# A change to a kernel

A Trainium2 kernel in raw Bass. Each change is traced through the code before it is run; then its result is given, and at the end why.

## The inputs

From the reference program:

~~~python
D_MODEL = 1024
BATCH = 1
SEQ = 256
DEPTH = 2
HEAD_DIM = 64
N_HEADS = D_MODEL // HEAD_DIM
N_MIXERS = 4
GROUP_HEADS = N_HEADS // N_MIXERS
GROUP_WIDTH = GROUP_HEADS * HEAD_DIM
D_FF = 4 * D_MODEL
NORM_EPS = 1e-6
Q_BLOCK = 128
NEG_INF = -1e30
FORCE = 1e30
TINY = 1e-30
N_BUCKETS = 32
MAX_DISTANCE = 128
N_BIAS_HEADS = 3 * GROUP_HEADS
MOBA_BLOCK = 256
MOBA_TOPK = 3
MOBA_Q_CHUNK = 64
NSA_KV_DIM = HEAD_DIM
CMP_LEN = 32
CMP_STRIDE = 16
CMP_HIDDEN = 256
SLC_LEN = 64
SLC_TOPN = 4
WINDOW = 512
DIFF_HALF = HEAD_DIM // 2
SPLIT_SIZES = ((GROUP_WIDTH,) * 3
               + (GROUP_WIDTH,) * 3
               + (GROUP_WIDTH,)
               + (NSA_KV_DIM,) * 6
               + (3 * GROUP_HEADS,)
               + (GROUP_WIDTH,) * 3)
D_IN = sum(SPLIT_SIZES)
GRID_W = 64
CTX_LEN = 256
N_MIXERS_2 = 3
CHUNK = 64
EPS = 1e-6
ALPHA = (2 * DEPTH) ** 0.25
BETA = (8 * DEPTH) ** -0.25
M_INNER = 2 * D_MODEL
M_HEADS = 4
M_DV = M_INNER // M_HEADS
M_DQK = M_DV // 2
def setup_inputs(seed=0):
    out = dict(first_inputs(seed))
    for name, value in second_inputs(seed + 1).items():
        if name != "x":
            out[name + "_2"] = value
    return out
def setup_inputs(seed=0):
    import zlib
    import numpy as np
    out = dict(_drawn_inputs(seed))
    spreads = {}
    factors = {'cmp_pos_k': 8.0,
     'cmp_pos_v': 3.117,
     'diff_lambda': 3.555,
     'ada_b_2': 5.054,
     'ffn_conv_b_2': 8.0,
     'm_conv_b_2': 8.0,
     'm_w_gates_2': 3.162,
     'm_norm_g_2': 8.0,
     'a_w_dq_2': 8.0,
     'a_q_norm_2': 8.0,
     'a_w_uq_2': 8.0,
     'a_w_dkv_2': 3.552,
     'a_kv_norm_2': 8.0,
     'a_w_out_2': 3.721}
    for name, (base, spread) in spreads.items():
        noise = np.random.default_rng([zlib.crc32(name.encode()), seed]).standard_normal(out[name].shape)
        drawn = base * np.exp(spread * noise) if base else spread * noise
        out[name] = jnp.asarray(drawn.astype(out[name].dtype))
    for name, factor in factors.items():
        out[name] = (out[name] * factor).astype(out[name].dtype)
    return out
~~~

## The kernel

This version passes the check below. Parts that the changes do not touch are left out, as marked.

~~~python
import math
from contextlib import ExitStack
import numpy as np
import concourse.bass as bass
from concourse import mybir
P = 128
F32 = mybir.dt.float32
ALU = mybir.AluOpType
ACT = mybir.ActivationFunctionType
AX = mybir.AxisListType.X
D = 1024
KD = D // P
T = 256
T2 = 2 * T
LAT = T
# ... lines 16 to 20 left out
SLOT = 2048
R = 2
BANKS = 8
# ... lines 24 to 38 left out
AH = 8
# ... lines 40 to 50 left out
class Tickets(Plan):
# ... lines 52 to 54 left out
    def add(self, name, count=1):
        while self.n % BANKS in self.held:
            first = self.held[self.n % BANKS]
            self.turns_of[first] = self.turns_of.get(first, 1) + 1
# ... lines 59 to 68 left out
    def turns(self, name, i=0):
        return self.turns_of.get(self.at[name] + i, 1)
# ... lines 71 to 96 left out
FR = mybir.dt.float32r
# ... lines 98 to 145 left out
class Group:
    def __init__(self, name, tickets, K, T_, src, natural=False, fresh=None, pair=False, gain=None):
        self.fresh, self.pair, self.gain = fresh, pair, gain
        self.name, self.tickets, self.K, self.T, self.src, self.natural = name, tickets, K, T_, src, natural
        across = tickets // (T_ // P) * 4 if natural else tickets
        self.kc = next(c for c in (8, 4, 2) if c * across <= SLOT // P)
        self.slots = -(-K // self.kc)
class Stream:
# ... lines 154 to 160 left out
    def group(self, *a, **kw):
        g = Group(*a, **kw)
        self.g[g.name] = g
        g.w0, g.s0, g.q0 = self.n, len(self.split), self.q
# ... lines 165 to 167 left out
        for j in range(g.slots):
            rows = min(g.kc, g.K - j * g.kc)
            self.split.append((g.w0 + j, g.q0 + j * g.kc + rows - 1, -(-2 * rows // g.kc)))
# ... lines 171 to 180 left out
def stream_plan():
# ... lines 182 to 203 left out
    w.group("a_ukv", AH, 2, T2, "ckv")
# ... lines 205 to 207 left out
    w.group("a_out", 8, AH, T, "aoT")
# ... lines 209 to 212 left out
def ticket_plan():
# ... lines 214 to 216 left out
    for l in range(DEPTH):
# ... lines 218 to 227 left out
        for p in range(NP + 2):
# ... lines 229 to 231 left out
            if p == CMP_AT:
                n.add(("kc", l))
# ... lines 234 to 292 left out
    n.add("a_ukv", AH)
# ... lines 294 to 297 left out
    for i in range(2 * AH + 4):
# ... lines 299 to 302 left out
        if i < 2 * AH and i % 2 == 0 and i != 2:
            n.add(("aS", i))
            n.add(("aS", i + 1))
        if 0 <= i - 2 < 2 * AH:
            n.add(("aPT", i - 2))
        if i >= 4 and i % 2 == 0 and (i - 4) // 2 < AH:
            n.add(("aO", (i - 4) // 2))
    n.add("a_out", 8)
# ... lines 311 to 322 left out
N = ticket_plan()
def W(name, i=0):
    return ST.w[name] + i
def G(*name):
    return ST.g[name if len(name) > 1 else name[0]]
class Count:
    def __init__(self):
        self.n = {}
    def __call__(self, sem, more=1):
        self.n[id(sem)] = self.n.get(id(sem), 0) + more
        return self.n[id(sem)]
def build(nc, tokens, stream, side, params, params1, consts, onehot, out, scratch):
    with ExitStack() as ctx:
        def sb(name, shape):
            return ctx.enter_context(nc.sbuf_tensor(name, shape, F32))
        def sem(name):
            return ctx.enter_context(nc.semaphore(name))
        bank = [ctx.enter_context(nc.psum_tensor(f"bank{i}", [P, 512], F32)) for i in range(BANKS)]
        ring = sb("ring", [P, R, SLOT])
        ws = ctx.enter_context(nc.sbuf_tensor("ws", [P, 2, 2, SLOT], FR))
# ... lines 343 to 346 left out
        slot_done = sem("slot_done")
        x_high = sem("input_high_ready")
        x_done = sem("input_split")
        chunk_done = sem("chunk_multiplied")
        bank_full = [sem(f"bank_full{i}") for i in range(BANKS)]
        bank_free = [sem(f"bank_free{i}") for i in range(BANKS)]
# ... lines 353 to 376 left out
        for name, n in (("qk", 16 * T), ("x2", 2 * T), ("x3", 512), ("vn", 6 * T), ("vsw", 280), ("mixed", KD * T),
                        ("act", 32 * T), ("bias", 12 * 384), ("cbias", 128), ("hid", 64), ("hrow", 4 * 128), ("hidg", 64), ("lamp", 64), ("kc", 32), ("vc", 64),
# ... lines 379 to 395 left out
        kcT = region(o("kc"), (16,))
# ... lines 397 to 407 left out
        side_slots = region(o("act"), (SIDE, SLOT))
        late_slots = region(o("qk"), (2, SLOT))
# ... lines 410 to 429 left out
        gate_weights = region(o("v"), (SLOT,))
# ... lines 431 to 443 left out
        for name, n in (("ckv", 2 * T2), ("cq", 3 * T), ("kr", T2), ("rt", 2 * T), ("kn", AH * T2), ("v", 4 * D), ("qn", AH * T),
                        ("qr", AH * T), ("oT", AH * T), ("ap", 4 * T2), ("apt", 2 * 4 * T), ("ast", 16 * 4),
# ... lines 446 to 452 left out
        kn = region(o("kn"), (AH, T2))
        av = region(o("v"), (4, D))
        qn = region(o("qn"), (AH, T))
        qr = region(o("qr"), (AH, T))
        aoT = region(o("oT"), (AH, T))
# ... lines 458 to 518 left out
        def ps(n, lo=0, hi=512):
            return bank[n % BANKS][:, lo:hi]
# ... lines 521 to 530 left out
        def split_x(q, i):
            return xs[:, i, ST.chunks[q][3] * T:ST.chunks[q][3] * T + ST.chunks[q][0].T]
# ... lines 533 to 541 left out
        def chunk_end(q):
            g, k, raised = ST.chunks[q][:3]
            if k < g.K - 1:
                return chunk_done, raised
            n = place(g, g.tickets - 1)[0]
            return bank_full[n % BANKS], n // BANKS + N.turns_of.get(n, 1)
# ... lines 548 to 551 left out
        def _(sp):
# ... lines 553 to 564 left out
            def load(w):
                sp.wait_ge(slot_done, w - R + 1)
# ... lines 567 to 576 left out
            def load_span(first, end):
                if end - first >= R:
                    with sp.Fori(0, (end - first) // R) as turn:
                        for i in range(R):
                            sp.wait_ge(slot_done, turn * R + (first + i - R + 1))
# ... lines 582 to 631 left out
        def _(pe):
            seen = Count()
            mm = nc.tensor.matmul
            def slot(w, kc):
                n = SLOT // kc
                return ring[:, w % R, 0:kc * n].rearrange("p (k n) -> p k n", k=kc)
            def side_weights(l, j, kc):
                pe.wait_ge(side_full[side_at(j)], 16 * (SIDE_A // SIDE * l + j // SIDE + 1))
                return side_slots[:, side_at(j), :].rearrange("p (k n) -> p k n", k=kc)
            def linear(g, first=0, end=None):
                N0 = N(g.name)
                for k in range(first, g.K if end is None else end):
                    w, j, q = g.w0 + k // g.kc, k % g.kc, g.q0 + k
                    if j == 0:
                        pe.wait_ge(slot_done, w + 1)
                    pe.wait_ge(x_done, q + 1)
                    cols = SLOT // g.kc
                    a = [ws[:, (g.s0 + k // g.kc) % 2, i, j * cols:(j + 1) * cols] for i in range(2)]
                    x = [split_x(q, i) for i in range(2)]
                    for p in range(g.tickets):
                        n, c = place(g, p)
                        if k == 0 and c == 0:
                            if n >= BANKS:
                                pe.wait_ge(bank_free[n % BANKS], n // BANKS)
                        for i, (wi, xi) in enumerate(((0, 0), (0, 1), (1, 0))):
                            first, last = k == i == c == 0, k == g.K - 1 and i == 2 and (c > 0 or not g.pair)
                            if not g.natural:
                                ins = mm(ps(n, c, c + g.T), a[wi][:, p * P:(p + 1) * P], x[xi], start=first, stop=last)
                            else:
                                nh = g.tickets // (g.T // P)
                                width = 396 if nh == 2 and g.T == T and p % 2 else 512
                                ins = mm(ps(n, 0, width), x[xi][:, (p // nh) * P:(p // nh + 1) * P],
                                         a[wi][:, (p % nh) * 512:(p % nh) * 512 + width], start=first, stop=last)
                        if k == g.K - 1:
                            if c or not g.pair:
# ... lines 667 to 672 stand in the diff
                n_part = N(("part", i))
                def piece(p, k):
                    a = [ws[:, (g.s0 + k // g.kc) % 2, j, (k % g.kc) * cols + p * P:(k % g.kc) * cols + p * P + P] for j in range(2)]
                    x = [split_x(g.q0 + k, j) for j in range(2)]
                    mm(ps(N0 + p, 0, g.T), a[0], x[0], start=False, stop=False)
                    mm(ps(N0 + p, 0, g.T), a[0], x[1], start=False, stop=False)
                    return mm(ps(N0 + p, 0, g.T), a[1], x[0], start=False, stop=k == g.K - 1)
                def sums(p):
                    pe.wait_ge(sq_ready, seen(sq_ready, 2))
                    if p == 0:
                        pe.wait_ge(bank_free[n_part % BANKS], n_part // BANKS)
                    for c in range(4):
                        src = (xT, sq2)[c % 2][:, p + c // 2, lo:]
                        ins = mm(bank[n_part % BANKS][32 * c:32 * c + 32, 0:g.T], ones[:, 0:32], src,
                                 start=p == 0, stop=p == KD - 2)
                    return ins
                pe.wait_ge(slot_done, w + 1)
                pe.wait_ge(x_done, g.q0 + k0 + 1)
                for p in range(3):
                    piece(p, k0)
                pe.wait_ge(x_done, g.q0 + k0 + 2)
                for p in range(KD):
                    if p >= 3:
                        ins = piece(p, k0)
                        if p == KD - 1:
                            ins.then_inc(chunk_done, 1)
                    n = N0 + p
                    piece(p, k0 + 1).then_inc(bank_full[n % BANKS], 1)
                    if p == 4:
                        sums(0)
                    if p == 6:
                        sums(2)
                sums(4)
                sums(6).then_inc(bank_full[n_part % BANKS], 1)
                pe.wait_ge(bank_free[n_part % BANKS], n_part // BANKS + 1)
                for j, name in enumerate(("mean", "var")):
                    n = N((name, i))
                    pe.wait_ge(bank_free[n % BANKS], n // BANKS)
                    mm(ps(n, 0, g.T), con[:, CON("sums") + j:CON("sums") + j + 1].to_broadcast([P, P]), psum[:, 0:g.T],
                       start=True, stop=True).then_inc(bank_full[n % BANKS], 1)
            def summed_linear(name, i, lo):
                g = G(*name)
                linear(g, 0, g.K - 2)
                summed_tail(g, i, lo)
            def keep_warm(n, at, cols, count):
                if n >= BANKS:
                    pe.wait_ge(bank_free[n % BANKS], n // BANKS)
                for _ in range(count):
                    mm(ps(n, at, at + cols), ones, con[:, 0:cols], start=True, stop=True)
            def sum_squares(n, src, chunks, cols, stationary, by_chunk=False):
# ... lines 723 to 726 left out
                for k in range(chunks):
                    if by_chunk:
                        pe.wait_ge(sq_ready, seen(sq_ready))
                    ins = mm(ps(n, 0, cols), stationary, src(k), start=(k == 0), stop=(k == chunks - 1))
# ... lines 731 to 744 left out
            mm(bank[n % BANKS][0:12, :], par1[0:33, PAR1("table"):PAR1("table") + 12], oh, start=True, stop=True).then_inc(bank_full[n % BANKS], 1)
            keep_warm(N(("proj", 0, 0)), T, T, 5)
            def group_sums(i):
                n = N(("sq", i))
                pe.wait_ge(bank_free[n % BANKS], n // BANKS)
                for j in range(2):
                    pe.wait_ge(sq_ready, seen(sq_ready, 2))
                    for c in range(4):
                        ins = mm(bank[n % BANKS][32 * c:32 * c + 32, 0:T], ones[:, 0:32], act[:, 4 * j + c, :],
                                 start=(j == 0), stop=(j == 1))
                ins.then_inc(bank_full[n % BANKS], 1)
            def spread_sum(i):
# ... lines 757 to 760 left out
                mm(ps(n, 0, T), con[:, CON("sums") + 2:CON("sums") + 3].to_broadcast([P, P]), relu[:, 1, 0:T],
                   start=True, stop=True).then_inc(bank_full[n % BANKS], 1)
            for l in range(DEPTH):
                linear(G("proj", l, 0), 0, 3)
                group_sums(2 * l)
                linear(G("proj", l, 0), 3, 4)
                spread_sum(2 * l)
                linear(G("proj", l, 0), 4, 6)
# ... lines 769 to 771 left out
                for t in range(2):
                    ins = mm(ps(n, t, t + 1), stat[:, 0, t * P:(t + 1) * P], ident[:, 0:1], start=True, stop=True)
                ins.then_inc(bank_full[n % BANKS], 1)
                linear(G("proj", l, 0), 6)
                if l == 0:
                    pe.wait_ge(dma_con, 16)
                linear(G("proj", l, 1))
                linear(G("nat", l), 0, 6)
# ... lines 780 to 785 left out
                for j in range(16):
                    for i in range(4):
                        ins = mm(bank[n % BANKS][32 * i:32 * i + 16, 0:P], x3[:, i // 2, j, :], wd[i][:, j, :],
                                 start=(j == 0), stop=(j == 15))
                ins.then_inc(bank_full[n % BANKS], 1)
                def scores(p):
                    two = [(UNITS[i], N(("S", l, i))) for i in (2 * p, 2 * p + 1)]
                    if two[0][0]["kind"] == "cmp":
                        for n in (N(("kc", l)), N(("vc", l))):
# ... lines 795 to 797 left out
                    for t in range(2):
                        for u, n in two:
                            f = slice(u["r"], u["r"] + u["kk"])
                            rows_q = qk[f, u["q"], t * P:t * P + P]
                            if u["kind"] == "cmp":
                                ins = mm(ps(n, 16 * t, 16 * t + 16), rows_q, kcT[f, :], start=True, stop=True)
                            elif t == 0:
                                ins = mm(ps(n, 0, 128), rows_q, qk[f, u["k"], 0:128], start=True, stop=True)
                            else:
                                ins = mm(ps(n, 128, 384), rows_q, qk[f, u["k"], :], start=True, stop=True)
# ... lines 808 to 812 left out
                linear(G("nat", l), 6, 7)
# ... lines 814 to 820 left out
                linear(G("nat", l), 7)
                def ada_unit(name, u, wd):
# ... lines 823 to 825 left out
                    for k in range(KD):
                        c = 32 * (k % 4)
                        ins = mm(bank[n % BANKS][c:c + 32, 0:T], cs[:, k, 2 * ADA_B - 2 - 2 * u:2 * ADA_B + 30 - 2 * u], wd[:, k, :],
                                 start=(u == 0 and k < 4), stop=(u == ADA_B - 1 and k >= 4))
                    return ins
                def ada_turned(b):
# ... lines 832 to 834 left out
                    for g in range(2):
                        ins = mm(ps(n, 2 * ADA_B * g, 2 * ADA_B * (g + 1)), arow[:, g * P:(g + 1) * P],
# ... lines 837 to 846 left out
                for p in range(NP + 2):
                    if 0 < p < NP:
                        scores(p)
                    if p == CMP_AT:
                        pe.wait_ge(hid_ready, seen(hid_ready))
                        n = N(("kc", l))
                        pe.wait_ge(bank_free[n % BANKS], n // BANKS)
                        for j in range(2):
                            ins = mm(ps(n, 0, 16), par1_at(("w2k", l), 128 * j, 128), hidg[:, j, :],
# ... lines 856 to 859 left out
                        for j in range(2):
                            ins = mm(bank[n % BANKS][0:16, 0:64], hidg[:, 2 + j, :],
# ... lines 862 to 895 left out
                    if p >= 2:
# ... lines 897 to 903 left out
                        for t in range(2):
                            for u, pt in two:
                                ob = bank[n % BANKS][u["row"]:u["row"] + 64, :]
                                if u["kind"] == "cmp":
                                    if t == 0:
                                        mm(ob[:, 0:256], vc[0:16, :], pt[0:16, 0:256], start=first, stop=False)
# ... lines 910 to 914 left out
                                if t == 0:
                                    mm(ob[:, 0:256], v, pt[:, 0:256], start=first, stop=False)
                                else:
                                    ins = mm(ob[:, 128:256], v, pt[:, 256:384], start=False, stop=last)
                        if last:
                            ins.then_inc(bank_full[n % BANKS], N.turns(("O", l, p - 2)))
                linear(G("out", l), 0, 2)
# ... lines 922 to 925 left out
                mm(ps(n), halves, relu[:, 0, :], start=True, stop=True).then_inc(bank_full[n % BANKS], 1)
                linear(G("out", l), 2, 3)
                ada_turned(0)
                linear(G("out", l), 3)
                linear(G("up", l, 0), 0, 3)
                group_sums(2 * l + 1)
                linear(G("up", l, 0), 3, 4)
                spread_sum(2 * l + 1)
                seen(rstd_ready, 2)
                linear(G("up", l, 0), 4)
                for i in range(1, 4):
                    linear(G("up", l, i))
                done = 0
                for u, k in enumerate(ADA_LATE):
                    linear(G("down", l), done, k)
# ... lines 941 to 947 left out
                linear(G("down", l), done, 30)
                ada_turned(1)
                linear(G("down", l), 30)
# ... lines 951 to 955 left out
            for i in range(4):
                linear(G("m_up", i))
# ... lines 958 to 962 left out
            for k in range(MK):
                pe.wait_ge(silu_ready, seen(silu_ready))
                ins = mm(ps(n), wd[:, k, :], xc[:, k, :], start=(k == 0), stop=(k == MK - 1))
            ins.then_inc(bank_full[n % BANKS], 1)
            linear(G("m_v", 0))
# ... lines 968 to 974 left out
            for h in range(1, MH):
                linear(G("m_v", h))
            pe.wait_ge(bank_free[N("m_aT") % BANKS], N("m_aT") // BANKS + 1)
            for h in range(MH):
                for z in range(2):
# ... lines 980 to 983 left out
                    mm(ps(n), ident[f, r:r + 1].to_broadcast([32, P]), rows[f, 0, :], start=True, stop=True).then_inc(bank_full[n % BANKS], 1)
                linear(G("m_qk", h), 0, 4)
                if h:
# ... lines 987 to 990 left out
                    mm(ps(n), ones, mqk[:, 0, :], start=True, stop=True).then_inc(bank_full[n % BANKS], 1)
                linear(G("m_qk", h), 4)
                linear(G("m_og", h), 0, 1)
                for n in range(N(("m_qk", h)), N(("m_qk", h)) + 4):
                    pe.wait_ge(bank_free[n % BANKS], n // BANKS + 1)
                for st_ in range(4):
# ... lines 997 to 999 left out
                    for c in range(2):
                        ins = mm(ps(n, 0, T2 - T_AT[st_]), mqk[:, 2 + c, st_ * P:(st_ + 1) * P], mqk[:, c, T_AT[st_]:],
                                 start=(c == 0), stop=(c == 1))
                    ins.then_inc(bank_full[n % BANKS], 1)
                linear(G("m_og", h), 1, 3)
# ... lines 1005 to 1008 left out
                for st_ in range(4):
                    for z in range(2):
                        ins = mm(bank[n % BANKS][32 * z:32 * z + 32, T_AT[st_]:T2], con[:, CON("pick") + 63 - h:CON("pick") + 95 - h],
                                 mP[:, z, OFF[st_]:OFF[st_] + T2 - T_AT[st_]], start=(st_ == 0), stop=(st_ == 3))
                ins.then_inc(bank_full[n % BANKS], 1)
                linear(G("m_og", h), 3, 5)
                pe.wait_ge(rden_ready, seen(rden_ready))
                for z in range(2):
# ... lines 1017 to 1020 left out
                    mm(ps(n), ident[f, r:r + 1].to_broadcast([32, P]), rows[f, 2, :], start=True, stop=True).then_inc(bank_full[n % BANKS], 1)
                linear(G("m_og", h), 5)
                pe.wait_ge(W_ready, seen(W_ready))
                for e in range(4):
# ... lines 1025 to 1027 left out
                    for st_ in range(4):
                        ins = mm(ps(n, T_AT[st_], T2), mv[:, st_, h * T2 + e * P:h * T2 + (e + 1) * P],
                                 mP[:, 0, OFF[st_]:OFF[st_] + T2 - T_AT[st_]], start=(st_ == 0), stop=(st_ == 3))
                    ins.then_inc(bank_full[n % BANKS], 1)
            out_ = G("m_out")
            def out_piece(p, k):
                n, cols = N("m_out", p), SLOT // out_.kc
                if k == 0:
                    pe.wait_ge(bank_free[n % BANKS], n // BANKS)
                a = [ws[:, out_.s0 % 2, j, k * cols + p * P:k * cols + p * P + P] for j in range(2)]
                x = [split_x(out_.q0 + k, j) for j in range(2)]
                mm(ps(n), a[0], x[0], start=k == 0, stop=False)
                mm(ps(n), a[0], x[1], start=False, stop=False)
                return mm(ps(n), a[1], x[0], start=False, stop=False)
            pe.wait_ge(slot_done, out_.w0 + 1)
            pe.wait_ge(x_done, out_.q0 + 1)
# ... lines 1044 to 1047 left out
            pe.wait_ge(x_done, out_.q0 + 2)
            for p in range(KD):
                if p == 4:
                    out_piece(KD - 1, 0).then_inc(chunk_done, 1)
                ins = out_piece(p, 1)
            ins.then_inc(chunk_done, 1)
            linear(out_, 2, out_.K - 2)
            summed_tail(out_, 0, 0)
            def ffn(l):
                for i in range((NFF // 2, 6)[l]):
                    linear(G("ffn_in", l, i))
                summed_linear(("ffn_out", l), 2 * l + 1, (0, LAT)[l])
            keep_warm(N(("ffn_in", 0, 0)), T, T, 11)
            ffn(0)
            keep_warm(N("a_dkv"), T, T, 11)
            linear(G("a_dkv"))
            linear(G("a_dq"), 0, 6)
            sum_squares(N("a_kvn"), lambda k: cks[:, k, :], 2, T2, ones)
            linear(G("a_dq"), 6)
            keep_warm(N("a_ukv"), T, T, 6)
            linear(G("a_ukv"))
            sum_squares(N("a_qn"), lambda k: cks[:, k, 0:T], 3, T, ones)
            linear(G("a_v"))
            for i in range(2):
                linear(G("a_uq", i))
# ... lines 1073 to 1079 stand in the diff
                        pe.wait_ge(bank_free[N(name, h // 2) % BANKS], N.at_end(name, h // 2))
                    for t in range(2):
                        n = N(("aS", i + t))
                        pe.wait_ge(bank_free[n % BANKS], n // BANKS)
                        mm(ps(n), qn[:, h, t * P:(t + 1) * P], kn[:, h, :], start=True, stop=False)
                    for t in range(2):
                        n, f = N(("aS", i + t)), slice(64 * t, 64 * t + 64)
                        mm(ps(n), qr[f, h, t * P:(t + 1) * P], krope[f, :], start=False, stop=True).then_inc(bank_full[n % BANKS], 1)
                if 0 <= i - 2 < 2 * AH:
                    j = i - 2
                    n = N(("aPT", j))
                    pe.wait_ge(ap_ready, seen(ap_ready))
                    if n >= BANKS:
                        pe.wait_ge(bank_free[n % BANKS], n // BANKS)
# ... lines 1094 to 1099 stand in the diff
                    if n >= BANKS:
                        pe.wait_ge(bank_free[n % BANKS], n // BANKS)
                    pe.wait_ge(bank_free[N(("aPT", 2 * h)) % BANKS], N(("aPT", 2 * h)) // BANKS + 1)
                    pe.wait_ge(bank_free[N(("aPT", 2 * h + 1)) % BANKS], N(("aPT", 2 * h + 1)) // BANKS + 1)
# ... lines 1104 to 1110 stand in the diff
            for c in range(2):
                for t in range(2):
                    n = N("oT", 2 * c + t)
                    pe.wait_ge(bank_free[n % BANKS], n // BANKS)
                for k in range(4):
                    pe.wait_ge(ln_ready, 4 * c + k + 1)
                    for t in range(2):
                        n = N("oT", 2 * c + t)
                        ins = nc.tensor.transpose(ps(n, k * P, (k + 1) * P), xT[:, 4 * c + k, LAT + t * P:LAT + (t + 1) * P],
                                                  ident)
                        if k == 3:
                            ins.then_inc(bank_full[n % BANKS], 1)
        @block.scalar
        def _(act_):
            seen = Count()
            own = Count()
            do = nc.scalar.activation
            def exp_ln_tables():
                act_.preload_act_table_set("natural_log_exp_and_others")
            def silu_tables():
# ... lines 1131 to 1134 left out
            def weights_to(s_):
                while fed["w"] <= s_:
                    i = fed["w"]
                    w = ST.split[i][0]
                    act_.wait_ge(slot_full[w % R], 16 * (w // R + 1))
                    if i >= 2:
                        act_.wait_ge(*chunk_end(ST.split[i - 2][1]))
                    halves_in = ST.split[i][2]
                    for half in range(halves_in):
                        c = slice(half * SLOT // 2, (half + 1) * SLOT // 2)
                        do(ws[:, i % 2, 0, c], ring[:, w % R, c], ACT.Copy).then_inc(w_high, 2 // halves_in)
                    fed["w"] += 1
            def feed_to(q_, ahead=True):
                while fed["q"] <= q_:
                    q = fed["q"]
                    g, k, _, _, before = ST.chunks[q]
                    s_ = g.s0 + k // g.kc
                    weights_to(s_)
                    if g.src == "ffa":
                        act_.wait_ge(ffa_ready, NFF * g.name[1] + k + 1)
                    elif g.fresh is not None:
                        act_.wait_ge(h_ready, KD * g.fresh + k + 1)
                    elif g.name in x_from:
                        n = N(x_from[g.name]) + k // 2
                        act_.wait_ge(bank_free[n % BANKS], n // BANKS + 1)
                    elif g.src == "act":
                        act_.wait_ge(act_ready, 16 * g.name[1] + k // 2 + 1)
                    if before is not None:
                        act_.wait_ge(*chunk_end(before))
                    if g.gain:
                        do(split_x(q, 0), source(g, k), ACT.Identity, scale=par_at(g.gain, k)).then_inc(x_high, 1)
                    else:
                        do(split_x(q, 0), source(g, k), ACT.Copy).then_inc(x_high, 1)
                    fed["q"] += 1
                    if ahead and (k % g.kc == 1 or k == g.K - 1) and follows(s_):
                        weights_to(s_ + 1)
# ... lines 1171 to 1187 left out
            def rstd(n, cols, count):
                act_.wait_ge(bank_full[n % BANKS], n // BANKS + 1)
                do(stat[:, 1, 0:cols], ps(n, 0, cols), ACT.Ln, bias=eps[:, :], scale=1.0 / count).then_inc(bank_free[n % BANKS], 1)
                act_.wait_ge(bank_free[n % BANKS], n // BANKS + 1)
                do(stat[:, 0, 0:cols], stat[:, 1, 0:cols], ACT.Exp, scale=-0.5).then_inc(rstd_ready, 1)
            for l in range(DEPTH):
                g = G("proj", l, 0)
                if l == 0:
                    for j in range(4):
                        pair_squares("xT", j)
                    weights_to(0)
# ... lines 1199 to 1252 left out
                for p in range(NP + 2):
                    if p == CMP_AT:
                        n = N(("kc", l))
# ... lines 1256 to 1294 left out
                    if l == 0 and 1 <= p <= 2:
                        for j in (2 * p - 2, 2 * p - 1):
                            n = N(("xC", j))
                            act_.wait_ge(bank_full[n % BANKS], n // BANKS + 1)
                            do(xT[:, 2 * j:2 * j + 2, 0:LAT], ps(n).rearrange("p (a b) -> p a b", a=2), ACT.Copy
# ... lines 1300 to 1310 left out
                weights_to(G("out", l).s0 + 1)
# ... lines 1312 to 1352 left out
            def centre_tap(dst, n, cols, w, b):
                return do(dst, ps(n, 0, cols), ACT.Identity, scale=w[:, 1:2], bias=b)
# ... lines 1355 to 1401 left out
            for h in range(MH):
# ... lines 1403 to 1424 left out
                if h < MH - 1:
                    weights_to(G("m_qk", h + 1).s0 + 1)
                else:
                    act_.wait_ge(hs_ready, 2 * MH - 2)
                    feed_to(G("m_out").q0 + 1, False)
                    weights_to(G("m_out").s0 + 1)
# ... lines 1431 to 1439 left out
            def layer_norm(i, lo, name, g=None):
                cols = T2 - lo
# ... lines 1442 to 1446 left out
                do(psum[:, 0:cols], ps(n, 0, cols), ACT.Copy).then_inc(bank_free[n % BANKS], 1)
                n = N(("mean", i))
                act_.wait_ge(bank_full[n % BANKS], n // BANKS + 1)
                do(stat[:, 1, 0:cols], ps(n, 0, cols), ACT.Square, scale=1.0 / D).then_inc(msq_ready, 1)
                act_.wait_ge(var_ready, i + 1)
                do(stat[:, 1, 0:cols], stat[:, 0, 0:cols], ACT.Ln).then_inc(act_own, 1)
                act_.wait_ge(act_own, own(act_own))
                do(stat[:, 0, 0:cols], stat[:, 1, 0:cols], ACT.Exp, scale=-0.5).then_inc(rstd_ready, 1)
# ... lines 1455 to 1511 left out
            weights_to(g.s0 + 1)
# ... lines 1513 to 1520 left out
            weights_to(up.s0)
# ... lines 1522 to 1531 left out
            for half in range(2):
                scale_residual(2, LAT, half)
            feed(up, 1)
            for h in range(AH):
# ... lines 1536 to 1545 left out
                    do(av[:, t, c * T2:(c + 1) * T2], ps(n), ACT.Copy).then_inc(bank_free[n % BANKS], 1)
            feed(G("a_uq", 0), 1)
            feed(G("a_uq", 1))
            for j in range(AH // 2):
                n = N(("a_uq", 1), j)
                act_.wait_ge(bank_full[n % BANKS], n // BANKS + 1)
                do(qn[:, 2 * j:2 * j + 2, :], pair_of(n), ACT.Copy).then_inc(bank_free[n % BANKS], 1)
            for i in range(2 * AH + 4):
                if i < 2 * AH:
                    n = N(("aS", i))
                    act_.wait_ge(amax_ready, seen(amax_ready))
                    do(ap_[:, i % 4, :], ps(n), ACT.Exp, bias=ast[:, i, 1:2], scale=A_SCALE,
                               accum_out=ast[:, i, 2:3]).then_inc(bank_free[n % BANKS], 1)
                if 0 <= i - 2 < 2 * AH:
                    j = i - 2
                    n = N(("aPT", j))
                    act_.wait_ge(bank_full[n % BANKS], n // BANKS + 1)
                    do(apt[:, (j // 2) % 2, :, (j % 2) * P:(j % 2 + 1) * P], ps(n).rearrange("p (a b) -> p a b", a=4),
                               ACT.Copy).then_inc(bank_free[n % BANKS], 1)
                if i >= 4 and i % 2 == 0 and (i - 4) // 2 < AH:
                    h = (i - 4) // 2
# ... lines 1567 to 1572 stand in the diff
            ffn(1, LAT)
            layer_norm(3, LAT, ("ffn_out", 1))
            for c in range(2):
                for t in range(2):
                    n = N("oT", 2 * c + t)
                    act_.wait_ge(bank_full[n % BANKS], n // BANKS + 1)
                    ins = do(osb[:, t, c * T2:(c + 1) * T2], ps(n), ACT.Copy)
                ins.then_inc(out_copied, 1)
        @block.vector
        def _(dve):
            seen = Count()
            own = Count()
            v = nc.vector
            stt = v.scalar_tensor_tensor
            fed = {"w": 0, "q": 0}
            def weights_to(s_):
                while fed["w"] <= s_:
                    i = fed["w"]
                    w = ST.split[i][0]
                    for half in range(ST.split[i][2]):
                        c = slice(half * SLOT // 2, (half + 1) * SLOT // 2)
                        dve.wait_ge(w_high, 2 * i + half + 1)
                        ins = v.tensor_tensor(ws[:, i % 2, 1, c], ring[:, w % R, c], ws[:, i % 2, 0, c].bitcast(F32), ALU.subtract)
                    ins.then_inc(slot_done, 1)
                    fed["w"] += 1
            def feed_to(q_, ahead=True):
                while fed["q"] <= q_:
                    q = fed["q"]
                    g, k, _, _, before = ST.chunks[q]
                    s_ = g.s0 + k // g.kc
                    weights_to(s_)
                    if g.src == "ffa":
                        dve.wait_ge(ffa_ready, NFF * g.name[1] + k + 1)
                    elif g.fresh is not None:
                        dve.wait_ge(h_ready, KD * g.fresh + k + 1)
                    elif g.name in x_from:
                        n = N(x_from[g.name]) + k // 2
                        dve.wait_ge(bank_free[n % BANKS], n // BANKS + 1)
                    elif g.src == "act":
                        dve.wait_ge(act_ready, 16 * g.name[1] + k // 2 + 1)
                    dve.wait_ge(x_high, q + 1)
                    if g.gain:
                        stt(split_x(q, 1), source(g, k), par_at(g.gain, k), split_x(q, 0).bitcast(F32),
                            ALU.mult, ALU.subtract).then_inc(x_done, 1)
                    else:
                        v.tensor_tensor(split_x(q, 1), source(g, k), split_x(q, 0).bitcast(F32),
                                        ALU.subtract).then_inc(x_done, 1)
                    fed["q"] += 1
                    if ahead and (k % g.kc == 1 or k == g.K - 1) and follows(s_):
                        weights_to(s_ + 1)
# ... lines 1623 to 1649 left out
            weights_to(0)
            dve.wait_ge(dma_head, 16)
            for l in range(DEPTH):
# ... lines 1653 to 1759 left out
                for p in range(NP + 1):
                    if 0 < p < NP:
                        logits(p)
                    if p >= 1:
# ... lines 1764 to 1775 left out
                        else:
# ... lines 1777 to 1796 left out
                            if u.get("c"):
# ... lines 1798 to 1815 left out
                weights_to(G("out", l).s0 + 1)
# ... lines 1817 to 1859 left out
            for k in range(KD):
                stt(xT[:, k, LAT:], xT[:, k, LAT:], par_at("g_final", k), stat[:, 0, 0:T], ALU.mult, ALU.mult
# ... lines 1862 to 1925 left out
            for h in range(MH):
# ... lines 1927 to 1997 left out
                for e in range(4):
                    if e == 1:
                        weights_to(nxt.s0 + 1)
# ... lines 2001 to 2034 left out
            def layer_norm(i, lo, g=None):
                n, cols = N(("mean", i)), T2 - lo
                def centre(k):
                    return stt(xT[:, k, lo:], ps(n, 0, cols), -1.0 / D, xT[:, k, lo:], ALU.mult, ALU.add).then_inc(centred_ready, 1)
# ... lines 2039 to 2041 left out
                stt(stat[:, 0, 0:cols], ps(m, 0, cols), 1.0 / D, stat[:, 1, 0:cols], ALU.mult, ALU.subtract
                    ).then_inc(bank_free[m % BANKS], 1)
                dve.wait_ge(bank_free[m % BANKS], m // BANKS + 1)
                v.tensor_scalar(stat[:, 0, 0:cols], stat[:, 0, 0:cols], 0.0, EPS, ALU.max, ALU.add).then_inc(var_ready, 1)
# ... lines 2046 to 2048 left out
                for k in range(KD):
                    dve.wait_ge(centred_ready, KD * i + k + 1)
                    v.tensor_tensor(xT[:, k, lo:], xT[:, k, lo:], stat[:, 0, 0:cols], ALU.mult).then_inc(z_ready, 1)
# ... lines 2052 to 2092 left out
            weights_to(g.s0 + 1)
# ... lines 2094 to 2097 left out
            def rotate(dst, n, lo):
# ... lines 2099 to 2101 left out
                for d, cols in dst:
                    ins = v.tensor_tensor(d, rt[0:64, 0, cols], rt[0:64, 1, cols], ALU.add)
# ... lines 2104 to 2109 left out
            weights_to(up.s0)
# ... lines 2111 to 2116 left out
            feed(up, 1)
            dve.wait_ge(rstd_ready, seen(rstd_ready))
            for k in range(3):
                ins = stt(cq[:, k, :], cq[:, k, :], par_at("q_norm", k), stat[:, 0, 0:T], ALU.mult, ALU.mult)
            ins.then_inc(ckn_ready, 1)
            dve.wait_ge(ckn_ready, own(ckn_ready))
            feed(G("a_v"), 1)
            feed(G("a_uq", 0), 1)
            feed_to(G("a_uq", 1).q0 + 2, False)
            def rotate_head(h):
                j, c = h // 2, h % 2 * T
                n = N(("a_uq", 0), j)
                dve.wait_ge(bank_full[n % BANKS], N.at_end(("a_uq", 0), j))
                ins = rotate([(qr[64 * t:64 * t + 64, h, t * P:t * P + P], slice(t * P, t * P + P)) for t in range(2)], n, c)
                if c == 0:
                    ins.then_inc(dve_own, 1)
                    dve.wait_ge(dve_own, own(dve_own))
                else:
                    ins.then_inc(bank_free[n % BANKS], N.turns(("a_uq", 0), j))
                    dve.wait_ge(bank_free[n % BANKS], N.at_end(("a_uq", 0), j))
# ... lines 2137 to 2144 stand in the diff
                    v.tensor_reduce(ast[:, i, 0:1], ps(n), AX, ALU.max, negate=True).then_inc(dve_own, 1)
                    dve.wait_ge(dve_own, own(dve_own))
                    v.tensor_scalar(ast[:, i, 1:2], ast[:, i, 0:1], A_SCALE, None, ALU.mult).then_inc(amax_ready, 1)
                if i:
                    j = i - 1
                    dve.wait_ge(bank_free[N(("aS", j)) % BANKS], N(("aS", j)) // BANKS + 1)
# ... lines 2151 to 2156 stand in the diff
            layer_norm(2, LAT, G("ffn_in", 1, 0))
            ffn(1, (1,))
            residual2(("ffn_out", 1), 1, 5, (1,), 3, 1, None)
            layer_norm(3, LAT)
def pack_constants():
    p = np.arange(P)[:, None]
    c = np.zeros((P, CON.n), np.float32)
    def put(name, a):
        c[:, CON(name):CON(name) + a.shape[1]] = a
    put("ident", np.eye(P))
    put("ones", np.ones((P, P)))
    keys = np.arange(T)[None, :]
    strict = np.where(np.concatenate([keys[:, :P] < p, keys < p + P], 1), 0.0, NEG)
    ends = 16 * np.arange(16)[None, :] + 31
    cmask = np.concatenate([(ends <= p + P * q) & (np.arange(16) < CMP_N) for q in range(2)], 1)
    keys = np.arange(P)[None, :]
    put("tri", np.concatenate([np.where(keys >= p, 0.0, -NEG), np.where(keys <= p, 0.0, -NEG)], 1))
    pick = np.zeros((P, 127))
    pick[:, 63] = 1
    put("pick", pick)
# ... lines 2177 to 2193 left out
def cols(v):
    return np.asarray(v).reshape(-1, P).T
def pack_params1(x, strict, cmask):
# ... lines 2197 to 2200 left out
    for l in range(DEPTH):
        pos = [np.asarray(x[k][l]).reshape(16, P).T for k in ("cmp_pos_k", "cmp_pos_v")]
        put(("pos", l), np.concatenate(pos, 1))
        put(("ada_b", l), np.repeat(cols(x["ada_b_2"][l]), 2, 1))
# ... lines 2205 to 2214 left out
def pack_params(x):
# ... lines 2216 to 2219 left out
    for l in range(DEPTH):
        put(("g_attn", l), cols(x["norm_attn"][l]))
        put(("g_mlp", l), cols(x["norm_mlp"][l]))
        put(("subln", l), np.tile(x["diff_subln"][l], 2)[:, None])
    put("g_final", cols(x["final_norm"]))
    for l in range(DEPTH):
        for i in range(2):
            put(("ln_g", l, i), cols(x["ln_g_2"][l][i]))
            put(("ln_b", l, i), cols(x["ln_b_2"][l][i]))
        put(("fconv_w", l), np.asarray(x["ffn_conv_w_2"][l]).reshape(3, NFF, P).transpose(2, 1, 0).reshape(P, -1))
        put(("fconv_b", l), cols(x["ffn_conv_b_2"][l]))
    conds = np.stack([cols(x["c_2"][0]), cols(x["c_ctx_2"])], 2)
    put("cond", conds.reshape(P, 16))
    put("mconv_w", np.asarray(x["m_conv_w_2"][0]).reshape(3, MK, P).transpose(2, 1, 0).reshape(P, -1))
    put("mconv_b", cols(x["m_conv_b_2"][0]))
# ... lines 2235 to 2239 left out
    put("m_norm", cols(x["m_norm_g_2"][0]))
    put("q_norm", cols(x["a_q_norm_2"][0]))
    put("kv_norm", cols(x["a_kv_norm_2"][0]))
    return a
def pack_stream(x):
    s = np.zeros((ST.n, P, SLOT), np.float32)
    side = np.zeros((DEPTH * SIDE_W + 1, P, SLOT), np.float32)
    def put(w, a, kc=None, s=s):
        k = a.shape[0] // P
        full = np.zeros((kc or k, P, SLOT // (kc or k)), np.float32)
        full[:k, :, :a.shape[1]] = a.reshape(k, P, a.shape[1])
        s[w] = full.transpose(1, 0, 2).reshape(P, SLOT)
    def group(name, *parts):
        g = ST.g[name]
        m = np.concatenate(parts, 1)
        for j in range(g.slots):
            rows = m[j * g.kc * P:(j + 1) * g.kc * P]
            put(g.w0 + j, rows, g.kc)
    for l in range(DEPTH):
# ... lines 2259 to 2261 left out
        kc, vc, ks, vs, kw, vw = (c(1792 + 64 * i, 64) for i in range(6))
        df = 2188
        group(("proj", l, 0), c(0, 512), c(768, 512))
        group(("proj", l, 1), c(1536, 256), c(df, 512), ks, kw, kc, vc)
# ... lines 2266 to 2300 left out
    a = np.asarray(x["a_w_ukv_2"][0]).reshape(2 * P, AH, 2, P)
    for i, name in enumerate(("a_ukv", "a_v")):
        group(name, a[:, :, i].reshape(2 * P, D))
    a = np.asarray(x["a_w_uq_2"][0]).reshape(3 * P, AH, 192)
# ... lines 2305 to 2307 left out
    group("a_out", np.asarray(x["a_w_out_2"][0]))
# ... lines 2309 to 2330 left out
~~~

## The check

Each version is built for the chip and then run in the instruction-level simulator with its race detector on. The run must end, and the outputs must be finite and agree with the reference within bounds. A version can fail by a data race, a semaphore race, a deadlock, NaN or inf, wrong values, a read of memory that it has not written, or a refusal by the build. The simulator fills memory that was never written with NaN and refuses most reads of bytes that still belong to an earlier tile.

## Change 1, to the kernel above

~~~diff
--- before.py
+++ after.py
@@ -667,6 +667,15 @@
                                 ins.then_inc(bank_full[n % BANKS], N.turns_of.get(n, 1))
                         elif p == g.tickets - 1:
                             ins.then_inc(chunk_done, 1)
+            def piece(g, p, k):
+                n, cols = N(g.name, p), SLOT // g.kc
+                if k == 0:
+                    pe.wait_ge(bank_free[n % BANKS], n // BANKS)
+                a = [ws[:, (g.s0 + k // g.kc) % 2, j, k % g.kc * cols + p * P:k % g.kc * cols + p * P + P] for j in range(2)]
+                x = [split_x(g.q0 + k, j) for j in range(2)]
+                mm(ps(n, 0, g.T), a[0], x[0], start=k == 0, stop=False)
+                mm(ps(n, 0, g.T), a[0], x[1], start=False, stop=False)
+                return mm(ps(n, 0, g.T), a[1], x[0], start=False, stop=False)
             def summed_tail(g, i, lo):
                 N0, k0 = N(g.name), g.K - 2
                 w, cols = g.w0 + k0 // g.kc, SLOT // g.kc
@@ -1073,7 +1082,11 @@
             pe.wait_ge(bank_free[N("a_dkv", 2) % BANKS], N("a_dkv", 2) // BANKS + 1)
             for n in range(N("a_v"), N("a_v", 8)):
                 pe.wait_ge(bank_free[n % BANKS], n // BANKS + 1)
+            out_ = G("a_out")
             for i in range(2 * AH + 4):
+                if i == 2 * AH:
+                    pe.wait_ge(slot_done, out_.w0 + 1)
+                    pe.wait_ge(x_done, out_.q0 + 2)
                 if i < 2 * AH and i % 2 == 0:
                     h = i // 2
                     for name in (("a_uq", 0), ("a_uq", 1)):
@@ -1094,6 +1107,11 @@
                     for t in range(4):
                         ins = nc.tensor.transpose(ps(n, t * P, (t + 1) * P), ap_[:, j % 4, t * P:(t + 1) * P], ident)
                     ins.then_inc(bank_full[n % BANKS], 1)
+                for p in {2 * AH: (0, 1), 2 * AH + 1: (2,)}.get(i, ()):
+                    piece(out_, p, 0)
+                if i == 2 * AH + 2:
+                    piece(out_, 0, 1)
+                    piece(out_, 1, 1)
                 if i >= 4 and i % 2 == 0 and (i - 4) // 2 < AH:
                     h = (i - 4) // 2
                     n = N(("aO", h))
@@ -1104,7 +1122,15 @@
                     for t in range(4):
                         ins = mm(ps(n, 0, T), av[:, t, h * P:(h + 1) * P], apt[:, h % 2, t, :], start=(t == 0), stop=(t == 3))
                     ins.then_inc(bank_full[n % BANKS], 1)
-            summed_linear(("a_out",), 2, LAT)
+            piece(out_, 2, 1)
+            for p in range(3, KD):
+                ins = piece(out_, p, 0)
+                if p == KD - 1:
+                    ins.then_inc(chunk_done, 1)
+                ins = piece(out_, p, 1)
+            ins.then_inc(chunk_done, 1)
+            linear(out_, 2, AH - 2)
+            summed_tail(out_, 2, LAT)
             keep_warm(N(("ffn_in", 1, 0)), T, T, 8)
             ffn(1)
             keep_warm(N("oT"), T, T, 12)
@@ -1567,6 +1593,11 @@
                     n = N(("aO", h))
                     act_.wait_ge(bank_full[n % BANKS], n // BANKS + 1)
                     do(aoT[:, h, :], ps(n, 0, T), ACT.Copy).then_inc(bank_free[n % BANKS], 1)
+                    if h in (3, 4):
+                        weights_to(G("a_out").s0 + h - 3)
+                    if h == 5:
+                        act_.wait_ge(bank_free[n % BANKS], n // BANKS + 1)
+                        feed_to(G("a_out").q0 + 3, False)
             act_.wait_ge(bank_free[N(("aO", AH - 1)) % BANKS], N(("aO", AH - 1)) // BANKS + 1)
             feed(G("a_out"))
             layer_norm(2, LAT, "a_out", G("ffn_in", 1, 0))
@@ -2137,8 +2168,8 @@
             for h in range(ROTATED_FIRST):
                 rotate_head(h)
             for i in range(2 * AH + 1):
-                if i == 6:
-                    weights_to(G("a_out").s0)
+                if i in (10, 13):
+                    weights_to(G("a_out").s0 + i // 12)
                 if i < 2 * AH:
                     n = N(("aS", i))
                     dve.wait_ge(bank_full[n % BANKS], n // BANKS + 1)
@@ -2151,6 +2182,9 @@
                     v.reciprocal(ast[:, j, 3:4], ast[:, j, 2:3]).then_inc(dve_own, 1)
                     dve.wait_ge(dve_own, own(dve_own))
                     v.tensor_scalar(ap_[:, j % 4, :], ap_[:, j % 4, :], ast[:, j, 3:4], None, ALU.mult).then_inc(ap_ready, 1)
+                if i == 2 * AH - 1:
+                    dve.wait_ge(bank_free[N(("aO", 3)) % BANKS], N(("aO", 3)) // BANKS + 1)
+                    feed_to(G("a_out").q0 + 3, False)
                 if 2 <= i < AH - ROTATED_FIRST + 2:
                     rotate_head(ROTATED_FIRST + i - 2)
             residual2("a_out", 1, 2, (1,), 2, 0, (1, 3))
~~~

### Trace

1. Hunks in order.
 - PE `piece(g, p, k)`: three matmuls into ticket `N(g.name, p)`, reading `ws` and `xs`, with a `bank_free` wait at k=0.
 - PE before the loop: `out_ = G("a_out")`. At i=16 there are waits `slot_done >= w0+1` and `x_done >= q0+2`.
 - PE inside the loop: pieces (0,0), (1,0) at i=16; (2,0) at i=17; (0,1), (1,1) at i=18.
 - PE after the loop: the remaining pieces, two `chunk_done` increments, `linear(out_, 2, 6)`, then `summed_tail`.
 - ACT: `weights_to(s0)` at h=3, `weights_to(s0+1)` at h=4, and at h=5 a wait plus `feed_to(q0+3, False)`.
 - DVE: `weights_to(s0)` moves from i=6 to i=10, `weights_to(s0+1)` is added at i=13, and at i=15 a wait on aO3 plus `feed_to(q0+3, False)`.

2. Shape of the group. `w.group("a_out", 8, AH, T, "aoT")` gives 8 tickets, K=8, T=256. `c * 8 <= 16` gives kc=2, so 4 slots with cols=1024. In `piece`, k=0 and k=1 both use `ws[:, s0 % 2]`, at offsets 0 and 1024, plus p*128. The largest end is 1024+896+128=2048, inside SLOT. These are the same addresses and the same hi·hi, hi·lo, lo·hi products as `linear`.

3. Does an early piece wait on a bank whose previous ticket PE has not yet issued? The printed plan ends: i=14 aS14, aS15, aPT12, aO5; i=15 aPT13; i=16 aPT14, aO6; i=17 aPT15; i=18 aO7; then a_out. With t as a_out 0, the previous tickets are:
 - a_out 0: t-8 = aS15
 - a_out 1: aPT12
 - a_out 2: aO5
 - a_out 3: aPT13
 - a_out 4: aPT14
 - a_out 5: aO6
 - a_out 6: aPT15
 - a_out 7: aO7

 Plan lines 299 to 302 are left out; the printed additions are followed. At i=16, aS15 and aPT12 have been issued by PE (i=14), and at i=17 so has aO5. ACT frees aS15 at its i=15, which needs only the amax of DVE i=15. Those waits are reachable.

4. Do the open accumulations in banks t, t+1, t+2 collide with the attention work still running? aPT14, aO6, aPT15 and aO7 occupy t-4, t-3, t-2 and t-1, all different banks modulo 8. So a `start` there clears no bits of a_out, and the start of a_out clears none of theirs. The PSUM page makes the clear a matter of one bank and the quadrants written, so the interleaving is harmless. DVE's read of aS15 precedes `amax_ready`, then ACT's exp, then the `bank_free` that piece (0,0) waits for.

5. Does DVE at i=10 wait for an ACT split that needs DVE i=10? `weights_to(s0)` needs `w_high` for s0. ACT's new call at h=3 stands at the end of ACT i=10, behind `act_.wait_ge(amax_ready, ...)` for i=10, which DVE raises after its call. If that call did the split, this would be a cycle. But the earlier version had DVE ask for s0 at i=6, while ACT's printed loop contained no split at all and its later feed stood after the loop; it completed. ACT therefore raises s0 before the loop. The printed mechanism is `feed(G("a_uq", 1))`, whose ahead branch at k = K-1 calls `weights_to(s_ + 1)`. The h=3 call is a no-op, and no cycle arises.

6. Slot s0+1. ACT performs it at i=12 (h=4) and DVE at i=13. ACT waits:
 - `slot_full` for w0+1. Its load needs `slot_done >= w0+1-2+1 = w0`, met by the last a_uq slot.
 - `chunk_end` of split s0-1, the last a_uq chunk, which PE issued before the loop.

 The end of ACT i=12 also needs aO4 full. PE i=12 needs `ap_ready` for j=10 (DVE i=11), and bank frees whose previous tickets are aPT6 for aS12, aO2 for aS13, aPT7 for aPT10 and aS10 for aO4. None needs DVE i=13. DVE's wait at i=13 therefore resolves. PE's remaining rotation dependencies are on `rotate_head`, whose calls end at i = AH-ROTATED_FIRST+1, below 10.

7. x chunks. ACT at i=14 has copied aO5, waits for that `bank_free`, then converts aoT heads 0 to 3. Those copies precede the head-5 copy on one queue; the PSUM page calls the ScalarE queue strict FIFO, and the own wait covers the last of them. The `before` waits depend on how many positions `xs` holds; its allocation is left out. The passing code puts two T2 chunks of m_out in it before `chunk_done` for the first: PE waits `x_done >= q0+2` and only then issues `out_piece(KD - 1, 0)`. Hence at least 4·T columns exist, and four T chunks can be live. With four positions, the predecessor of chunk q0+3 is q0-1, the last a_uq chunk, already multiplied. ACT does not wait on a_out itself.

8. DVE at i=15 waits aO3's `bank_free`, then `x_high` up to q0+4. Who writes the heads it reads? ACT at i=4,6,8,10, and `x_high` is raised by ACT after its own wait. aO3 and aS15 share a bank (aS15 is aO3+8), but the value n//8+1 is reached first by aO3, and aS15's increment makes it only larger. DVE i=15 needs ACT i=14, which needs PE i=14 (aO5), which needs DVE i=13's ap_ready. DVE has already raised amax for i=15 and ap_ready for j=14 before this block. PE i=16 can transpose aPT14 and pass `x_done >= q0+2` without a cycle.

9. Is ap_ or apt reuse disturbed by the delays? ACT's exp i writes `ap_[i % 4]`, last read by transpose i-4, whose `bank_full` ACT waited on at i-2. The waits are unchanged, and added stalls remove none. The apt halves keep the same ACT and PE order too: ACT waits aO(h) full before the copies for head h+2.

10. Counts after the loop. Piece (7,0) raises `chunk_done` once and piece (7,1) once, in order, as two `linear` chunks would. PE matmuls complete in order, so the chunk 0 increment covers pieces 0 to 6 of k=0. Chunk 1's increment follows (2,1) and (0..1,1). `linear(out_, 2, 6)` starts k=2 with a `slot_done` wait for w0+1+1 and `start` false, and ends at K-2, just as `summed_linear` did. `summed_tail(out_, 2, LAT)` has the same arguments. Each (p,k) pair for k=0,1 occurs once: p=0,1,2 early and at the tail, 3 to 7 in the final loop. a_out 7 waits on aO7's copy, which ACT makes at i=18 without needing PE again.

11. Continued feeding. ACT then reaches chunk q0+4 by `weights_to(s0+2)`, which waits `chunk_done` for chunk 1; PE needs only slots s0 and s0+1 to get there. Slot s0+3 waits for chunk 3, which PE can multiply from x chunks already fed. DVE follows the same `fed` counters; the body of `residual2` is left out. ACT still waits aO7 before converting heads 4 to 7, and `x_high` carries that to DVE.

12. Names. `summed_tail` defines its own local `piece(p, k)`, so the new outer one is not shadowed wrongly. Rebinding `out_` happens after the last `out_piece` call. Nothing is left undefined.

13. Weighing. The riskiest access is the early `piece(out_, 0, 0)` into aS15's bank while attention continues. `pe.wait_ge(bank_free[n % BANKS], n // BANKS)` closes it, and `x_done >= q0+2` closes its operands. The residual doubt is in the left-out `xs` size and plan lines. The forecast is a pass.

Verdict before the run: it passes the check (chance of passing: 85 in 100).

### Result

The version passed the check.

## Why change 1 passed

A near version deadlocked:

~~~text
DeadlockException: Deadlock detected!
simulate(): machine quiescent with 21 timeline(s) still parked — deadlock:
  core 0 I-12384: parked on SemWait { wait: SyncWait { sync_type: semaphore, id: 150, ant_name: Some("attention_weights_ready"), wait_mode: sem_ge_imm, wait_value: Some(12), wait_reg: None }, receive_overhead_ns: 12 }
  core 0 I-17729: parked on SemWait { wait: SyncWait { sync_type: semaphore, id: 148, ant_name: Some("max_ready"), wait_mode: sem_ge_imm, wait_value: Some(13), wait_reg: None }, receive_overhead_ns: 8 }
[cut]
~~~

From that version to this one:

~~~diff
--- before.py
+++ after.py
@@ -2169,6 +2169,6 @@
                 rotate_head(h)
             for i in range(2 * AH + 1):
-                if i in (10, 12):
-                    weights_to(G("a_out").s0 + i // 2 - 5)
+                if i in (10, 13):
+                    weights_to(G("a_out").s0 + i // 12)
                 if i < 2 * AH:
                     n = N(("aS", i))
~~~

The tightest spot is the second weight split of `a_out`. ACT makes it in head 4's branch (`if h in (3, 4)`), at the end of its i=12, after `act_.wait_ge(amax_ready, seen(amax_ready))` for i=12, a wait for 13. DVE's `weights_to` waits for that split through `dve.wait_ge(w_high, 2 * i + half + 1)`, and stands before the `amax_ready` increment of its own turn.

The near version asked for it at DVE i=12. DVE then needed ACT's i=12 split, while ACT needed DVE's 13th maximum. The message shows ACT's side, `max_ready` at 13. I-12384, waiting for `attention_weights_ready` at 12, is likely PE at i=13, wanting j=11, which DVE raises later in i=12. DVE's own parked wait is in the cut part.

`if i in (10, 13):` lets DVE raise maximum 13 and weights 12 first. ACT's remaining i=12 waits need only j=10 from DVE, raised at i=11, so the split arrives.

The request at i=10 is the same in both versions. Had ACT first split slot s0 at its i=10, the stop would have been at 11, so that split was already made.

The deciding rule comes from the code: no engine may wait for work its partner places behind the waiter's own later increment.

The trace in hindsight. The forecast was right. Step 6 decided it: it places ACT's split at i=12 and DVE's request at i=13, and shows that none of PE's i=12 waits needs DVE i=13. It did not say that i=12 would deadlock, though step 5 tested that same cycle for i=10. Step 5 rested on the earlier version's completion and on the left-out `feed` and `follows`; the near run's stop at 13 rather than 11 supports it. Steps 3, 6 and 8 relied on the printed plan additions, step 7 on the left-out `xs` allocation, step 11 on the left-out `residual2`. The pass settles these in the simulator; a chip was not run.

To carry over. When a two-engine weight split moves into a loop, compare the partner's iteration and its place within it with the waiter's next increment: a request in the same iteration, ahead of that increment, deadlocks if the partner needs the increment first.
